# A change to a kernel

A Trainium2 kernel in Tile. Each change is traced through the code before it is run; then its result is given, and at the end why.

## The inputs

From the reference program:

~~~python
D_MODEL = 1024
BATCH = 1
SEQ = 1024
DEPTH = 1
N_HEADS_A = 4
HEAD_QK = 64
HEAD_V = 2 * HEAD_QK
ATTN_WIDTH = N_HEADS_A * HEAD_V
Q_BLOCK = 128
CONV_WIDTH = 512
CONV_KERNEL = 31
Q_COLS = N_HEADS_A * 2 * HEAD_QK
K_COLS = N_HEADS_A * 2 * HEAD_QK
V_COLS = ATTN_WIDTH
GLU_COLS = 2 * CONV_WIDTH
GATE_COLS = 2 * D_MODEL
IN_COLS = Q_COLS + K_COLS + V_COLS + GLU_COLS + GATE_COLS
D_FF = ((8 * D_MODEL + 3 * 256 - 1) // (3 * 256)) * 256
N_BUCKETS = 32
MAX_EXACT = 16
MAX_DISTANCE = 128
EPS = 1e-6
NEG_INF = -1e30
kernel_name = 'hybrid_diffattn_conformer_adaln_block'
_first_inputs = setup_inputs
_narrow_inputs = setup_inputs
~~~

The reference program's inputs, by name, type and shape:

~~~text
x: float32 [1, 1024, 1024]
c: float32 [1, 1024]
w_ada: float32 [1, 1024, 6144]
b_ada: float32 [1, 6144]
norm1_g: float32 [1, 1024]
norm2_g: float32 [1, 1024]
final_g: float32 [1024]
w_in: float32 [1, 1024, 4608]
lambda_q1: float32 [1, 64]
lambda_k1: float32 [1, 64]
lambda_q2: float32 [1, 64]
lambda_k2: float32 [1, 64]
rel_bias: float32 [32, 4]
attn_sub_g: float32 [1, 128]
w_o_attn: float32 [1, 512, 1024]
conv_w: float32 [1, 31, 512]
conv_b: float32 [1, 512]
conv_ln_g: float32 [1, 512]
conv_ln_b: float32 [1, 512]
w_o_conv: float32 [1, 512, 1024]
b_o_conv: float32 [1, 1024]
w_out: float32 [1, 1024, 1024]
w_ffn_in: float32 [1, 1024, 5632]
w_ffn_out: float32 [1, 2816, 1024]
~~~

## The kernel

This version passes the check below. Parts that the changes do not touch are left out, as marked.

~~~python
import math
from contextlib import ExitStack
from functools import partial
import concourse.bass as bass
import concourse.tile as tile
from concourse import mybir
from concourse.masks import make_identity
from concourse._compat import with_exitstack
F32 = mybir.dt.float32
F32R = mybir.dt.float32r
AF = mybir.ActivationFunctionType
ALU = mybir.AluOpType
# ... lines 13 to 15 left out
D = 1024
KD = D // P
KH = KD // 2
# ... lines 19 to 23 left out
NFF = DFF // P
# ... lines 25 to 27 left out
HB = 512
# ... lines 29 to 81 left out
O_CB = 72
O_LNG = 76
# ... lines 84 to 89 left out
def tile_hybrid_block(ctx: ExitStack, tc: tile.TileContext, xT, vecs, cvec, lamv, relb, bsel, bmask, jrev,
# ... lines 91 to 110 left out
    V, A, T, G = Engine(nc.vector), Engine(nc.scalar), Engine(nc.tensor), nc.gpsimd
# ... lines 112 to 115 left out
    wp = ctx.enter_context(tc.tile_pool(name="wp", bufs=2))
    tp = ctx.enter_context(tc.tile_pool(name="tp", bufs=4))
    sp = ctx.enter_context(tc.tile_pool(name="sp", bufs=NSLOT))
    dp = ctx.enter_context(tc.tile_pool(name="dp", bufs=1, space=bass.MemoryType.DRAM))
    def slot(name, dt=F32):
        return sp.tile([P, S], dt, tag="s4", name=name)
    def t2(name, dt=F32):
        return tp.tile([P, HB], dt, tag="t2", name=name)
# ... lines 124 to 128 left out
    def hf_sl(hf):
        return slice(hf * HB, (hf + 1) * HB)
    def split_hi(dst, src, scale=1.0):
        return A.activation(dst, src, AF.Copy, scale=scale)
    def split(hi, lo, src):
        split_hi(hi, src)
        V.tensor_tensor(out=lo, in0=src, in1=hi.bitcast(F32), op=ALU.subtract)
    def modulate(hi, lo, tmp, x, rstd, scale, shift):
        V.scalar_tensor_tensor(out=tmp, in0=x, scalar=scale, in1=rstd, op0=ALU.mult, op1=ALU.mult)
        A.activation(hi, tmp, AF.Identity, bias=shift)
        V.scalar_tensor_tensor(out=lo, in0=tmp, scalar=shift, in1=hi.bitcast(F32), op0=ALU.add, op1=ALU.subtract)
    class Weights:
        def __init__(self, src, n, name):
            self.src, self.n, self.name = src, n, name
        def load(self):
            self.raw = wp.tile([P, D], F32, tag="wraw", name=f"wr_{self.name}")
            if len(self.src.shape) == 3:
                k = self.src.shape[0]
                nc.sync.dma_start(self.raw[:, :self.n].rearrange("p (a n) -> p a n", a=k),
                                  self.src.rearrange("a p n -> p a n"))
            else:
                nc.sync.dma_start(self.raw[:, :self.n], self.src)
        def high(self):
            self.hi = wp.tile([P, D], F32R, tag="whi", name=f"wh_{self.name}")
            split_hi(self.hi[:, :self.n], self.raw[:, :self.n])
        def low(self):
            self.lo = wp.tile([P, D], F32R, tag="wlo", name=f"wl_{self.name}")
            V.tensor_tensor(out=self.lo[:, :self.n], in0=self.raw[:, :self.n], in1=self.hi.bitcast(F32)[:, :self.n],
                            op=ALU.subtract)
# ... lines 158 to 175 left out
    def sum_squares(st, m, src, n=KD, dve=False, one=False):
        sq = t2("sq")[:, 0:st.shape[-1]]
        if dve:
            last = V.tensor_tensor(out=sq, in0=src, in1=src, op=ALU.mult)
        else:
            last = A.activation(sq, src, AF.Square)
# ... lines 182 to 190 left out
    def rstd_from(pss, scale, after=None, new=None):
        if after is not None:
            table("natural_log", after)
        rs = []
        for ps in pss:
            r = (new or t2)("rstd")[:, 0:ps.shape[-1]]
            rs.append(r)
            lns = A.activation(r, ps, AF.Ln, bias=eps, scale=scale)
        with tc.issue_after(lns.ins):
            for r in rs:
                A.activation(r, r, AF.Exp, scale=-0.5)
        return rs
    def col(g, k):
        return cols[:, g * KD + k:g * KD + k + 1]
    def ada_sum(g, k, ch, run=lambda f, *a, **kw: f(*a, **kw)):
        i = g * KD + k
        run(V.tensor_tensor_reduce, out=ch, in0=ch, in1=crow, scale=1.0, scalar=bada[:, i:i + 1], op0=ALU.mult,
            op1=ALU.add, accum_out=col(g, k))
# ... lines 209 to 213 left out
    def ada_fetch(pool, tag, bufs=1):
# ... lines 215 to 229 left out
    def conv_steps(p, n):
        cv.append(u[p])
        cw = O_CW + p * CONV
        bias = vec[:, O_CB + p:O_CB + p + 1]
        def tap(s):
            return vec[:, cw + CONV - 1 - s:cw + CONV - s]
        for a in range(S - n, -1, -n):
            src = u[p]
# ... lines 238 to 270 left out
    bsum = small[:, 12:12 + KH]
# ... lines 272 to 279 left out
        V.tensor_scalar(out=bada[:, g * KD:(g + 1) * KD], in0=bada[:, g * KD:(g + 1) * KD], scalar1=1.0, scalar2=None,
                        op0=ALU.add)
# ... lines 282 to 293 left out
        return psG.tile([P, HB], F32, tag="G", name=name)
    with tc.tile_pool(name="psS", bufs=2, space=bass.MemoryType.PSUM) as psS, \
            tc.tile_pool(name="psT", bufs=2, space=bass.MemoryType.PSUM) as psT:
        def bankT(name):
            return psT.tile([P, HB], F32, tag="T", name=name)
        def rms_stat(get, dve=False):
# ... lines 300 to 318 left out
        def evac_q(ps, qk, hf):
            hs = hf_sl(hf)
            for j in range(2):
                q = qk[0][j]
                split_hi(q[rows(j), hs], ps[rows(j)], -0.125)
                V.scalar_tensor_tensor(out=q[rows(1 - j), hs], in0=ps[rows(j)], scalar=-0.125,
                                       in1=q.bitcast(F32)[rows(j), hs], op0=ALU.mult, op1=ALU.subtract)
        def evac_k(ps, qk, hf):
            hs = hf_sl(hf)
            for j in range(2):
# ... lines 329 to 331 left out
                V.tensor_tensor(out=qk[2][j][rows(j), hs], in0=ps[rows(j)], in1=kd.bitcast(F32)[rows(j), hs],
                                op=ALU.subtract)
# ... lines 334 to 336 left out
        with tc.tile_pool(name="st", bufs=2) as st:
            def xtile(k, hf):
                t = st.tile([P, HB], F32, tag="xs", name=f"xs{k}", bufs=NXB)
                nc.sync.dma_start(t, xT[k][:, hf_sl(hf)])
                return t
            def ada_load(k):
                adas.append([])
                for g in range(2):
                    ch = st.tile([P, D], F32, tag="ada", name="adac", bufs=NAD)
                    nc.sync.dma_start(ch, w_ada[g, k])
                    adas[k].append(ch)
            def wv_load(k):
                wr = st.tile([P, D], F32, tag="wvr", name="wvr", bufs=NWV)
                nc.sync.dma_start(wr.rearrange("p (a n) -> p a n", a=2), w_v[k:k + 2].rearrange("a p n -> p a n"))
                return wr
            def wv_hi(k):
                wh = slot(f"wvh{k}", F32R)
                act(split_hi, wh, wvr[k // 2])
                wvh.extend([wh[:, 0:HB], wh[:, HB:S]])
                wvs.append(wh)
            def wv_lo(k):
                wl = slot(f"wvl{k}", F32R)
                vec_(V.tensor_tensor, out=wl, in0=wvr[k // 2], in1=wvs[k // 2].bitcast(F32), op=ALU.subtract)
                wvl.extend([wl[:, 0:HB], wl[:, HB:S]])
            def wqk_load():
                for j in range(2):
                    raw = wp.tile([P, D], F32, tag="wraw", name="wqk")
                    nc.sync.dma_start(raw, w_in[j * H])
                    wqr.append(raw)
            def wqk_split(j):
                hi = wp.tile([P, D], F32R, tag="whi", name="wqkh")
                lo = wp.tile([P, D], F32R, tag="wlo", name="wqkl")
                act(split_hi, hi, wqr[j])
                vec_(V.tensor_tensor, out=lo, in0=wqr[j], in1=hi.bitcast(F32), op=ALU.subtract)
                wqk.append((hi, lo))
# ... lines 372 to 375 left out
            wvr.append(wv_load(0))
# ... lines 377 to 382 left out
            for j in range(2):
                pe(T.matmul, bcs[j], ones[0:1, :], crow[0:1, hf_sl(j)], start=True, stop=True)
# ... lines 385 to 388 left out
            for k in range(KD):
                sq = t2("sq")
                sqs.append(sq)
                act(A.activation, sq, xs[k], AF.Square)
                if k in KS:
                    j = KS.index(k)
                    act(A.activation, crow[:, hf_sl(j)], bcs[j], AF.Silu)
                if 0 < k < KD - 1:
                    vec_(V.tensor_tensor, out=sqs[0], in0=sqs[0], in1=sq, op=ALU.add)
# ... lines 398 to 404 left out
            act(A.activation, r0, ps, AF.Ln, bias=eps, scale=1.0 / D)
            act(A.activation, r0, r0, AF.Exp, scale=-0.5)
# ... lines 407 to 410 left out
            hs = hf_sl(0)
            def xn(k):
                if k < KD:
                    vec_(V.tensor_tensor, out=xs[k], in0=xs[k], in1=r0, op=ALU.mult)
            def lo0(k):
                vec_(V.tensor_tensor, out=hlo[k][:, hs], in0=xs[k], in1=hhi[k].bitcast(F32)[:, hs], op=ALU.subtract)
# ... lines 417 to 421 left out
            for k in range(KD):
                act(A.activation, xs[k], xs[k], AF.Identity, bias=col(0, k), scale=col(1, k))
# ... lines 424 to 426 left out
                if k % 2 == 0 and k + 2 < KD:
                    wvr.append(wv_load(k + 2))
# ... lines 429 to 445 left out
                vt = [(slice(t * P, (t + 1) * P), vps[t // 2][:, hf_sl(t % 2)]) for t in range(4)]
# ... lines 447 to 453 left out
                for i in range(QS[k - 1] if k else 0, QS[k]):
                    ks = slice(i * P, (i + 1) * P)
                    for j, w in enumerate(wqk):
                        mm3(gps[j], w[0][:, ks], w[1][:, ks], hhi[i][:, 0:HB], hlo[i][:, 0:HB], i == 0, i == KD - 1)
                for i in range(len(xs1), X1[k]):
                    xs1.append(xtile(i, 1))
            vf.extend(slot(f"vf{h}") for h in range(H))
            for t in range(4):
                evac_v(vps[t // 2][:, hf_sl(t % 2)], t)
# ... lines 463 to 468 left out
            for k in range(KD):
                ks = slice(k * P, (k + 1) * P)
                for j, w in enumerate(wqk):
                    mm3(gps[j], w[0][:, ks], w[1][:, ks], hhi[k][:, HB:S], hlo[k][:, HB:S], k == 0, k == KD - 1)
                for t in range(4, 8):
                    tcs = slice(t * P, (t + 1) * P)
                    mm3(vps[t // 2 - 2][:, hf_sl(t % 2)], hhi[k][:, tcs], hlo[k][:, tcs], wvh[k], wvl[k],
# ... lines 476 to 478 left out
            for t in range(4, 8):
                evac_v(vps[t // 2 - 2][:, hf_sl(t % 2)], t)
# ... lines 481 to 486 left out
        for j in range(2):
            V.tensor_tensor(out=lt[:, 2 * j, :], in0=lt[:, 2 * j, :], in1=lt[:, 2 * j + 1, :], op=ALU.mult)
            V.tensor_reduce(out=le[:, j:j + 1], in_=lt[:, 2 * j, :], axis=AX.X, op=ALU.add)
        A.activation(le, le, AF.Exp)
        V.tensor_tensor(out=nlam, in0=le[:, 0:1], in1=le[:, 1:2], op=ALU.subtract)
        V.tensor_scalar(out=nlam, in0=nlam, scalar1=LAM_INIT, scalar2=-1.0, op0=ALU.add, op1=ALU.mult)
        V.tensor_scalar(out=g08, in0=vec[:, O_SUBG:O_SUBG + 1], scalar1=(1.0 - LAM_INIT) * 2.0 ** -32, scalar2=None,
                        op0=ALU.mult)
# ... lines 495 to 502 left out
        V.tensor_tensor(out=bm[:H, 0:384], in0=bps[:H, 0:384], in1=bm[:H, 0:384], op=ALU.add)
# ... lines 504 to 516 left out
        class Proj:
            def __init__(self, col, begin, evac):
                self.begin, self.evac = begin, evac
                self.w = Weights(w_in[col], D, f"in{col}")
            def step(self, s):
# ... lines 522 to 527 left out
                mm3(self.ps, self.w.hi[:, ks], self.w.lo[:, ks], hhi[k][:, hf_sl(hf)], hlo[k][:, hf_sl(hf)],
# ... lines 529 to 531 left out
        def copy_half(ps, t, hf):
            A.activation(t[:, hf_sl(hf)], ps, AF.Copy)
# ... lines 534 to 540 left out
        def k_proj(h):
            def begin():
                qks[h].extend(k_tiles(h))
                return qks[h]
            return Proj(H + h, begin, evac_k)
        def lin_proj(p):
            def begin():
                u.append(slot(f"u{p}"))
# ... lines 549 to 555 left out
        def ga_proj(m):
            def begin():
                y.append(slot(f"y{m}"))
# ... lines 559 to 561 left out
        for h in range(H):
            work.extend([lin_proj(h), gate_proj(h)])
            work.extend([q_proj(h + 1), k_proj(h + 1)] if h < H - 1 else [ga_proj(m) for m in range(NGA)])
        pos = [0, 0]
        def project(n):
            for _ in range(n):
# ... lines 568 to 570 left out
                if i + 1 < len(work):
                    nxt = work[i + 1].w
                    if s_ == WL[0]:
                        nxt.load()
                    if s_ == WL[1]:
                        nxt.high()
                    if s_ == WL[2]:
                        nxt.low()
                work[i].step(s_)
                pos[:] = (i, s_ + 1) if s_ < 2 * KD - 1 else (i + 1, 0)
        class Softmax:
            def __init__(self, h, i, qk):
                self.h, self.i, self.qk, self.n = h, i, qk, (i + 1) * P
                st = tp.tile([P, 16], F32, tag="mn", name="mn", bufs=4)
                self.mn, self.ls = st[:, 0:4], st[:, 4:6]
# ... lines 586 to 588 left out
            def scores(self, j, ps):
                q, kd, kl = self.qk[0][j], self.qk[1][j], self.qk[2][j]
                qs = slice(self.i * P, (self.i + 1) * P)
                for c0 in range(0, self.n, HB):
                    cs = slice(c0, min(self.n, c0 + HB))
                    T.matmul(ps[:, cs], q[:, qs], kd[:, cs], start=True, stop=False)
                    T.matmul(ps[:, cs], q[:, qs], kl[:, cs], start=False, stop=True)
            def softmax(self, j, ps, e):
                mn, n, w0 = self.mn, self.n, self.w0
                init = mn[:, 2 + j:3 + j] if self.i >= 2 else 3.0e38
                V.tensor_tensor_reduce(out=ps[:, w0:n], in0=ps[:, w0:n], in1=self.bw, scale=1.0, scalar=init,
                                       op0=ALU.add, op1=ALU.min, accum_out=mn[:, j:j + 1])
                A.activation(e[:, :n], ps[:, :n], AF.Exp, bias=mn[:, j:j + 1], scale=-1.0,
                             accum_out=self.ls[:, j:j + 1])
            def run(self, j):
                mn, w0 = self.mn, self.w0
                if self.n > HB:
# ... lines 606 to 610 left out
                    self.es.append(e)
                elif j == 0:
                    pt = psS.tile([P, S], F32, tag="S", name="sc")
                    et = wt.tile([P, S], F32, tag="e", name="e", bufs=4)
                    pss = [pt[:, hf_sl(j)] for j in range(2)]
                    self.es = [et[:, hf_sl(j)] for j in range(2)]
# ... lines 617 to 623 left out
        def weights(es, ls, n):
            V.reciprocal(ls, ls)
            if n >= E2A:
                V.tensor_tensor(out=ls[:, 1:2], in0=ls[:, 1:2], in1=nlam, op=ALU.mult)
                A.activation(es[1][:, :n], es[1][:, :n], AF.Copy, scale=ls[:, 1:2])
            else:
                V.tensor_scalar(out=es[1][:, :n], in0=es[1][:, :n], scalar1=ls[:, 1:2], scalar2=nlam, op0=ALU.mult,
                                op1=ALU.mult)
            V.scalar_tensor_tensor(out=es[0][:, :n], in0=es[0][:, :n], scalar=ls[:, 0:1], in1=es[1][:, :n],
                                   op0=ALU.mult, op1=ALU.add)
            return es[0]
        def turn(jp, t, ws):
            last = t == jp
            wps = bankT("wps")
            for kb in (2 * t, 2 * t + 1):
                for qi in range(2):
# ... lines 640 to 642 left out
                    if last and kb == 2 * jp + 1:
                        c0 = 2 * P
                    T.transpose(wps[:, c0:c0 + P], ws[qi][:, kb * P:(kb + 1) * P], ident)
            n = 3 * P if last else 4 * P
            th, tl = (wt.tile([P, n], F32R, tag=f"wt{n}", name=nm, bufs=2 if last else 6) for nm in ("wth", "wtl"))
# ... lines 648 to 662 left out
        class Norm:
            sc = 2.0 ** (10 - 7 - 64)
            def __init__(self, h, hf):
                self.af = aT[h][:, hf_sl(hf)]
            def square(self):
                self.sq = t2("asq")
                A.activation(self.sq, self.af, AF.Square, scale=2.0 ** -5)
            def rsqrt(self):
# ... lines 671 to 673 left out
                A.activation(self.r, self.ps, AF.Ln, bias=eps64, scale=self.sc)
                A.activation(self.r, self.r, AF.Exp, scale=-0.5)
                self.last = A.activation(self.sq, self.r, AF.Square)
            def newton(self):
                V.scalar_tensor_tensor(out=self.sq, in0=self.ps, scalar=heps, in1=self.sq, op0=ALU.add, op1=ALU.mult)
                A.activation(self.sq, self.sq, AF.Copy, bias=1.5, scale=-0.5 * self.sc)
            def scale(self):
                V.tensor_tensor(out=self.r, in0=self.r, in1=self.sq, op=ALU.mult)
                V.scalar_tensor_tensor(out=self.r, in0=self.ps, scalar=SQ_MAX, in1=self.r, op0=ALU.is_lt, op1=ALU.mult)
                V.scalar_tensor_tensor(out=self.af, in0=self.af, scalar=g08, in1=self.r, op0=ALU.mult, op1=ALU.mult)
        conv_pool.append(wt)
# ... lines 685 to 687 left out
        for h in range(H):
            aT.append(slot(f"a{h}"))
            vh = slot(f"vh{h}", F32R)
            vl = slot(f"vl{h}", F32R)
# ... lines 692 to 702 left out
            def C_(n):
                if n and convs:
                    ntaps[0] += n
                    with tc.issue_after(V.last.ins):
# ... lines 707 to 714 left out
            def T_(jp, *ts):
                for t in ts:
                    tw.setdefault(jp, []).append(turn(jp, t, (wf[2 * jp], wf[2 * jp + 1])))
            def V_(jp):
                av_pair(h, jp, tw[jp], vh, vl)
            def W_(hf):
                split(vh[:, hf_sl(hf)], vl[:, hf_sl(hf)], vf[h][:, hf_sl(hf)])
            def Y_(hf, stage):
                if stage == 0:
                    nm[hf] = Norm(h, hf)
                (nm[hf].square, nm[hf].rsqrt, nm[hf].newton, nm[hf].scale)[stage]()
            def G_(stage):
                if stage == 0:
                    assert pos[0] > 4 * h + 1
                    with tc.issue_after(nm[0].last.ins):
# ... lines 730 to 732 left out
                else:
# ... lines 734 to 736 left out
                    G_.last = V.tensor_tensor(out=u[h], in0=u[h], in1=gts[h], op=ALU.mult)
                    if h < NCA:
                        convs.append(conv_steps(h, HB))
            steps = dict(F=F_, C=C_, S=S_, N=N_, T=T_, V=V_, W=W_, Y=Y_, G=G_)
            for x in PLAN[h].split():
                steps[x[0]](*[int(a) for a in x[1:].split(",")])
            gated = G_.last
# ... lines 744 to 746 left out
    with tc.tile_pool(name="ps2", bufs=6, space=bass.MemoryType.PSUM) as ps2, ExitStack() as fxs:
# ... lines 748 to 751 left out
        def bank(name):
            return ps2.tile([P, HB], F32, tag="B", name=name)
        conv_pool[0] = sx
        convs.extend(conv_steps(p, S) for p in range(NCA, NCV))
        class ConvNorm:
            def means(self):
# ... lines 758 to 760 left out
                for p in range(1, NCV):
                    V.tensor_tensor(out=acc, in0=cv[0] if p == 1 else acc, in1=cv[p], op=ALU.add)
                self.acc = acc
            def center(self):
                for hf in range(2):
                    ps = bankG("mu")
                    T.matmul(ps, ones, self.acc[:, hf_sl(hf)], start=True, stop=True)
                    mu = t2("mu")
                    A.activation(mu, ps, AF.Copy, scale=1.0 / (NCV * P))
                    for p in range(NCV):
                        cf = cv[p][:, hf_sl(hf)]
                        V.tensor_tensor(out=cf, in0=cf, in1=mu, op=ALU.subtract)
            def squares(self):
                self.sqs = []
                for hf in range(2):
                    for p in range(NCV):
                        sq = t2("csq")
                        self.last = A.activation(sq, cv[p][:, hf_sl(hf)], AF.Square)
                        if p:
                            V.tensor_tensor(out=self.sqs[hf], in0=self.sqs[hf], in1=sq, op=ALU.add)
                        else:
                            self.sqs.append(sq)
            def scales(self):
# ... lines 784 to 786 left out
                self.rs = rstd_from(pvs, 1.0 / (NCV * P), self.last)
            def finish(self):
                for p in range(NCV):
                    for hf in range(2):
                        cf = cv[p][:, hf_sl(hf)]
                        V.tensor_tensor(out=cf, in0=cf, in1=self.rs[hf], op=ALU.mult)
                for p in range(NCV):
                    ch, cl = slot(f"cvh{p}", F32R), slot(f"cvl{p}", F32R)
                    cacts.append((ch, cl))
                    A.activation(cv[p], cv[p], AF.Silu, bias=vec[:, O_LNB + p:O_LNB + p + 1],
                                 scale=vec[:, O_LNG + p:O_LNG + p + 1])
# ... lines 798 to 804 left out
        def ga(m, w, low):
            y.append(xslot(f"y{m}"))
            for hf in range(2):
                ps = (bankG if m == NGA else bank)("ga")
                gemm_half(ps, w, hacts, hf)
                A.activation(y[m][:, hf_sl(hf)], ps, AF.Sigmoid)
                advance(convs, CG[hf])
                if hf == 0:
                    low()
                    if m == NGA:
                        split_a(range(AS, H))
        def oa(m0, w, low):
            for i, m in enumerate((m0, m0 + 1)):
                for hf in range(2):
                    ps = bank("oa")
                    gemm_half(ps, [t[:, i * HB:(i + 1) * HB] for t in w], aacts, hf)
                    V.tensor_tensor(out=y[m][:, hf_sl(hf)], in0=ps, in1=y[m][:, hf_sl(hf)], op=ALU.mult)
                    advance(convs, CO[i])
                    if i == 0 and hf == 1:
                        low()
        def gc(m, w, low):
            sgcs.append(slot(f"sgc{m}"))
            for hf in range(2):
                f = stages.get((m, hf))
                if f == cn.finish:
                    low()
                    low = lambda: None
# ... lines 832 to 835 left out
                A.activation(sgcs[m][:, hf_sl(hf)], ps, AF.Sigmoid)
                advance(convs, CG[hf])
                if hf == 0:
                    low()
                ada_step(sx, AG[2 * m + hf], True)
        jobs = [(ga, m, Weights(w_in[GA + m], D, f"ga{m}")) for m in range(NGA, KD)]
        for m in range(0, KD, 2):
            i = [j[1] for j in jobs].index(m + 1) + 1
            jobs.insert(i + OAD if m + 2 < KD else len(jobs), (oa, m, Weights(w_oa[m:m + 2], D, f"oa{m}")))
        jobs.extend((gc, m, Weights(w_in[GA + KD + m], D, f"gc{m}")) for m in range(KD))
# ... lines 846 to 848 left out
        jobs[1][2].load()
        jobs[1][2].high()
        aacts = []
        def split_a(hs):
            for h in hs:
                aacts.append((slot(f"ah{h}", F32R), slot(f"al{h}", F32R)))
                split(*aacts[h], aT[h])
        split_a(range(AS))
        def run(jobs):
            for i, (job, m, w) in enumerate(jobs):
                nxt = jobs[i + 1] if i + 1 < len(jobs) else None
                if nxt and i:
                    nxt[2].load()
                    nxt[2].high()
                low = nxt[2].low if nxt else lambda: None
                if job == oc and m == 0:
                    in_order(OCH, (T, V))
                job(m, (w.hi, w.lo), low)
        yacts = []
        x1 = []
        h2acts = []
        def oc(m0, w, low):
            for i, m in enumerate((m0, m0 + 1)):
                yh = slot(f"yh{m}", F32R)
                yl = slot(f"yl{m}", F32R)
                yacts.append((yh, yl))
                for hf in range(2):
                    hs = hf_sl(hf)
                    sg = sgcs[m][:, hs]
                    ps = bank("oc")
                    gemm_half(ps, [t[:, i * HB:(i + 1) * HB] for t in w], cacts, hf)
                    V.scalar_tensor_tensor(out=sg, in0=ps, scalar=vec[:, O_BOC + m:O_BOC + m + 1],
                                           in1=sg, op0=ALU.add, op1=ALU.mult)
                    V.tensor_tensor(out=sg, in0=y[m][:, hs], in1=sg, op=ALU.add)
                    split(yh[:, hs], yl[:, hs], sg)
                    if i == 0 and hf == 1:
                        low()
                ada_step(sx, AO[m], OCH)
        class Norm2:
            def __init__(self, hf):
                self.hs = hf_sl(hf)
                self.one = hf == 0
            def add(self, m):
                self.sq = t2("sq")
                last = A.activation(self.sq, x1[m][:, self.hs], AF.Square)
                if m == 0:
                    self.acc = self.sq
                elif m < KD - 1 or self.one:
                    V.tensor_tensor(out=self.acc, in0=self.acc, in1=self.sq, op=ALU.add)
                if m == KD - 3:
                    self.last = last
            def stat(self):
                st = bankG("st2")
                T.matmul(st, ones, self.acc, start=True, stop=self.one)
                if not self.one:
                    T.matmul(st, ones, self.sq, start=False, stop=True)
                self.r = rstd_from([st], 1.0 / D, self.last)[0]
            def scale(self, m):
                x = x1[m][:, self.hs]
                V.scalar_tensor_tensor(out=x, in0=x, scalar=col(4, m), in1=self.r, op0=ALU.mult, op1=ALU.mult)
            def shift(self, m):
                x = x1[m][:, self.hs]
                A.activation(x, x, AF.Identity, bias=col(3, m))
            def apply(self, m):
                self.scale(m)
                self.shift(m)
        norms = [Norm2(hf) for hf in range(2)]
        x1_d = dp.tile([KD, P, S], F32, name="x1_d")
        g_d = dp.tile([NFF, P, S], F32, name="g_d")
        gs_d = dp.tile([NST * 7, P, S], F32R, name="gs_d")
        acts = {}
        fx, ada_last = [], []
        def fslot(name, dt=F32):
            return fx[0].tile([P, S], dt, tag="raw", name=name, bufs=2)
        def act_block(name, j, src):
            t = slot(f"{name}_{j}", F32R)
            acts.setdefault(name, []).append(t)
            split(t[:, :HB], t[:, HB:], src)
        def apply0(m):
            norms[0].apply(m)
            act_block("A11" if m < KH else "A12", m % KH, x1[m][:, :HB])
        def wo(i, w, low):
            hf, m = divmod(i, KD)
            hs = hf_sl(hf)
            if i == 0:
                ada_step(None, len(ada_in), OCH)
                sxs.close()
                fx.append(fxs.enter_context(tc.tile_pool(name="fx", bufs=1)))
                for _ in range(2):
                    ada_fetch(fx[0], "raw", 2)
            if hf == 0:
                x1.append(slot(f"x1_{m}"))
                nc.sync.dma_start(x1[m], xT[m])
            low()
            ps = bank("wo")
            gemm_half(ps, w, yacts, hf)
            if i == KD + WS:
                norms[0].stat()
            V.scalar_tensor_tensor(out=x1[m][:, hs], in0=ps, scalar=col(2, m), in1=x1[m][:, hs],
                                   op0=ALU.mult, op1=ALU.add)
            G.dma_start(x1_d[m][:, hs], x1[m][:, hs])
            norms[hf].add(m)
            ada_step(fx[0], AW[hf][m], OCH)
# ... lines 952 to 957 stand in the diff
                for n in range(LEAD):
                    prepare(n)
        class Pair:
            PRODUCTS = (("A11", "B11", "X"), ("S1", "T1", "Z"), ("S2", "T2", "X"), ("S4", "B22", "Z"),
                        ("S3", "T3", "X"), ("A12", "B21", "Y"), ("A22", "T4", "X"))
            n = HB
            def __init__(self, i):
                self.i = i
                self.up = i % 2 == 1
                self.f = i // 2 * 2
                self.w, self.banks, self.kept = {}, {}, {}
            def shape(self, ap):
                return ap
            def raw(self, odd):
                if odd:
                    return fx[0].tile([P, D], F32, tag="raw", name="rawu", bufs=2)
                return wp.tile([P, D], F32, tag="wraw", name="rawg")
            def load(self):
                raw = []
                for n in range(2):
                    raw.append(self.raw(self.up))
                    nc.sync.dma_start(raw[n], w_fi[self.f + n + (NFF if self.up else 0)])
                (b11, b21), (b12, b22) = ((t[:, :HB], t[:, HB:]) for t in raw)
                self.b = dict(B11=b11, B21=b21, B12=b12, B22=b22)
            def source(self, name):
                b, n = self.b, self.n
                if name == "T1":
                    self.t = fx[0].tile([P, S], F32, tag="tt", name="tt", bufs=2)
                if name[0] == "T":
                    b[name] = self.shape(self.t[:, n:2 * n] if name == "T3" else self.t[:, :n])
                    x, y = dict(T1=("B12", "B11"), T2=("B22", "T1"), T3=("B22", "B12"), T4=("B21", "T2"))[name]
                    V.tensor_tensor(out=b[name], in0=b[x], in1=b[y], op=ALU.subtract)
                return b[name]
            def prepare(self, p):
                self.low(self.high(p))
            def high(self, p):
                name = self.PRODUCTS[p][1]
                src = self.b[name] if name in self.b else self.source(name)
# ... lines 996 to 1004 stand in the diff
                return acts[name]
            def product(self, p, part=None):
                an, bn, x = self.PRODUCTS[p]
                part = part or range(self.n // P)
                if part[0] == 0:
                    self.first = x not in self.banks
                first = self.first
                if first and part[0] == 0:
                    self.banks[x] = bank("f" + x.lower())
                w = self.w[bn]
                for k in part:
                    a = self.blocks(an)[k]
                    ks = slice(k * P, (k + 1) * P)
                    ls = slice(self.n + k * P, self.n + (k + 1) * P)
                    mm3(self.banks[x], w[:, ks], w[:, ls], a[:, :HB], a[:, HB:], first and k == 0,
                        k == self.n // P - 1, skip_group_check=not first)
            def keep(self, name, x):
                self.kept[name] = t2("kept" + name)
                A.activation(self.kept[name], self.banks[x], AF.Copy)
            def out(self, hf, n, x, kept=None):
                sg = hidden[self.f + n] = hidden.get(self.f + n) or slot(f"g{self.f + n}")
                sg, ps = sg[:, hf_sl(hf)], self.banks[x]
                if not self.up:
                    if kept:
                        V.tensor_tensor(out=sg, in0=ps, in1=self.kept[kept], op=ALU.add)
                    A.activation(sg, sg if kept else ps, AF.Silu)
                    return
                if kept:
                    t = self.kept[kept]
                    V.tensor_tensor(out=t, in0=ps, in1=t, op=ALU.add)
                    ps = t
                V.tensor_tensor(out=sg, in0=ps, in1=sg, op=ALU.mult)
            def evacuate(self, p):
                if p == 0:
                    self.keep("a", "X")
                elif p == 1:
                    self.keep("c", "Z")
                elif p == 2:
                    self.keep("b", "X")
                elif p == 3:
                    self.out(0, 1, "Z", "b")
                elif p == 4:
                    self.out(1, 1, "X", "c")
                    self.store(1)
                elif p == 5:
                    self.out(0, 0, "Y", "a")
                else:
                    self.out(1, 0, "X")
                    self.store(0)
            def store(self, n):
                f = self.f + n
                if self.up and f // 2 not in STR and f < NFF - 2:
                    G.dma_start(g_d[f], hidden[f])
        class Group(Pair):
# ... lines 1059 to 1065 left out
            def load(self):
                b = []
                for n in range(2):
                    raw = self.raw(self.up)
                    c0 = 2 * P * STR[0] + self.g * 2 * self.n
                    nc.sync.dma_start(raw[:, :2 * self.n], w_fo[self.m + n][:, c0:c0 + 2 * self.n])
                    t = raw[:, :2 * self.n].rearrange("p (a h n) -> p h a n", h=2, n=P)
                    b.append((t[:, 0], t[:, 1]))
                (b11, b21), (b12, b22) = b
                self.b = dict(B11=b11, B21=b21, B12=b12, B22=b22)
            def blocks(self, name):
                return gacts[self.g][name]
            def evacuate(self, p):
                hf, n, x = self.OUT[p]
                t = x1[self.m + n][:, hf_sl(hf)]
                V.scalar_tensor_tensor(out=t, in0=self.banks[x], scalar=col(5, self.m + n), in1=t, op0=ALU.mult,
                                       op1=ALU.add)
        def g_steps(i):
            a11, a21 = (hidden[2 * i][:, hf_sl(hf)] for hf in range(2))
            a12, a22 = (hidden[2 * i + 1][:, hf_sl(hf)] for hf in range(2))
            def step(name, src, x=None, y=None, op=ALU.subtract):
                def f():
                    t = src
                    if x is not None:
                        t = src if src is not None else t2("gs1")
                        V.tensor_tensor(out=t, in0=x, in1=y, op=op)
                    if name in ("A11", "S1", "S4"):
                        b = slot("gst", F32R)
                    else:
                        b = fx[0].tile([P, D], F32R, tag="wb", name="gstw", bufs=NWB - 4)
                    split_hi(b[:, :HB], t)
                    def rest():
                        V.tensor_tensor(out=b[:, HB:], in0=t, in1=b[:, :HB].bitcast(F32), op=ALU.subtract)
                        G.dma_start(gs_d[(i - STR[0]) * 7 + GB.index(name)], b)
                    return rest
                return f
            return [step("A12", a12), step("A22", a22), step("A11", a11), step("S1", None, a21, a22, ALU.add),
                    step("S3", a21, a11, a21), step("S2", a11, a22, a21), step("S4", a12, a12, a11)]
        hidden = {}
        pairs = [Pair(i) for i in range(NFF)]
        order = [(pairs[j], p) for p in (0, 5, 1, 2, 3, 4, 6) for j in range(2)]
        order += [(g, p) for g in pairs[2:] for p in range(7)]
        nblock, nfx = [0], [NWB - 4]
        def weight_block():
            n = nblock[0] % (nfx[0] + 4)
            nblock[0] += 1
            if n < nfx[0]:
                return fx[0].tile([P, D], F32R, tag="wb", name="wb", bufs=NWB - 4)
            return wp.tile([P, D], F32R, tag="whi" if n % 2 else "wlo", name="wbp")
# ... lines 1115 to 1124 stand in the diff
                    if 0 <= i - k < KH:
# ... lines 1126 to 1144 stand in the diff
            split_hi(t[:, :HB], src)
# ... lines 1146 to 1163 stand in the diff
        in_order(True, (T, V, A))
        for m in range(WA[KD], KD):
            apply0(m)
        two = pairs[:2]
        V.tensor_tensor(out=bsum, in0=cols[:, 3 * KD:3 * KD + KH], in1=cols[:, 3 * KD + KH:4 * KD], op=ALU.add)
        def products(p):
            for k in range(KH):
                for g in two:
                    g.product(p, (k,))
        def evacuations(p):
# ... lines 1174 to 1210 stand in the diff
        evacuations(6)
        prepare(16)
        nprep = 17
        gacts = {}
        x1 = []
        ORDER = [a for a, b, x in Pair.PRODUCTS]
        wanted = [(g, name, k) for g in range(NST // GP) for name in ORDER for k in range(GP)]
        def fetch_blocks(group, n):
            while n and wanted and wanted[0][0] == group:
                n -= 1
                g, name, k = wanted.pop(0)
                if GP * ORDER.index(name) + k in ((2, 3), (3, 4), (5, 6))[g]:
                    t = fx[0].tile([P, D], F32R, tag="wb", name="gbw", bufs=NWB - 4)
                else:
                    t = slot("gb", F32R)
                nc.gpsimd.dma_start(t, gs_d[(g * GP + k) * 7 + GB.index(name)])
                gacts.setdefault(g, {}).setdefault(name, []).append(t)
        def x1r():
            x1.append(slot(f"x1r{len(x1)}"))
            with tc.issue_after(T.last.ins):
                nc.sync.dma_start(x1[-1], x1_d[len(x1) - 1])
        seq = pairs + [Group(i) for i in range(NST // GP * KD // 2)]
        order += [(g, p) for g in seq[NFF:] for p in range(7)]
        late = []
        for n, (g, p) in enumerate(order):
            if n < 14:
                continue
            i = n // 7
            first = i < NFF
            if p == (1 if first else 3) and i + 2 < len(seq):
                seq[i + 2].load()
            g.product(p)
            if first and g.up and p == 4 and g.i // 2 in STR:
                late = g_steps(g.i // 2)
            lows = []
            for _ in range(2):
                if nprep < len(order) and nprep <= n + (LEAD if n < 16 else LEAD - 1 if nprep < 7 * NFF else LEAD2):
                    nfx[0] = NWB - 6 if nprep < 7 * NFF else 2
                    h = order[nprep][0]
                    lows.append(partial(h.low, h.high(order[nprep][1])))
                    nprep += 1
            if late:
                lows.append(late.pop(0)())
            g.evacuate(p)
            for f in lows:
                f()
            if first:
                if not g.up and p == 5 and ada_todo and g.i >= 4:
                    (c, k), ch = ada_todo.pop(0), slot("ada2")
                    nc.sync.dma_start(ch, w_ada[c, k])
                    ada_last.append((c, k, ch))
# ... lines 1262 to 1269 left out
            else:
                if p in (3, 5) and len(x1) < KD:
                    x1r()
                if i == NFF + 1 and p < 2:
                    with tc.issue_after(T.last.ins):
                        G.dma_start(g_d[NFF - 2 + p], hidden[NFF - 2 + p])
# ... lines 1276 to 1280 left out
        def fetch(f):
            raw = slot(f"gl{f}", F32R)
            nc.sync.dma_start(raw.bitcast(F32), g_d[f])
            return raw
        def g_split(f, raw):
            hi = slot(f"gh{f}", F32R)
# ... lines 1287 to 1293 left out
        for q in range(0, KD, S // (n * P)):
            nm = S // (n * P)
            lo = slot("fol", F32R)
            hi = slot("foh", F32R)
            raw = wp.tile([P, D], F32, tag="wraw", name="for")
# ... lines 1299 to 1302 left out
            for i in range(nm):
                wl.append((hi[:, i * n * P:(i + 1) * n * P], lo[:, i * n * P:(i + 1) * n * P]))
        parts = (slice(0, HB), slice(HB, HB + HB // 2), slice(HB + HB // 2, S))
# ... lines 1306 to 1310 left out
        def end(hs, engine):
            sums = rest if hs == parts[-1] else [accs[hs]]
            for i, t in enumerate(sums):
                T.matmul(stf[hs], ones, t, start=(i == 0 and not rest), stop=(i == len(sums) - 1))
            r = rstd_from([stf[hs]], 1.0 / D, lasts[hs], fslot if hs != parts[-1] else None)[0]
            for m in range(KD):
                t = x1[m][:, hs]
                if weighted(hs, m):
                    engine.tensor_tensor(out=t, in0=t, in1=r, op=ALU.mult)
                else:
                    V.scalar_tensor_tensor(out=t, in0=t, scalar=fg(m), in1=r, op0=ALU.mult, op1=ALU.mult)
                (nc.scalar if m % 2 and hs == parts[-1] else nc.sync).dma_start(outT[m][:, hs], t)
        for i, hs in enumerate(parts):
            nt = hs.stop - hs.start
            stf[hs] = bankG("stf")[:, 0:nt]
            one = hs != parts[-1]
            for m in range(KD):
                ps = bank("fo")[:, 0:nt]
                for k, (ah, al) in enumerate(g_acts):
                    ks = slice(k * P, (k + 1) * P)
                    mm3(ps, wl[m][0][:, ks], wl[m][1][:, ks], ah[:, hs], al[:, hs], k == 0, k == n - 1)
                    if not one and m == KD - 1 and k == 1:
                        T.matmul(stf[hs], ones, accs[hs], start=True, stop=False)
                if i and m == EP:
                    end(parts[i - 1], G)
                t = x1[m][:, hs]
                V.scalar_tensor_tensor(out=t, in0=ps, scalar=col(5, m), in1=t, op0=ALU.mult, op1=ALU.add)
                final = KD - 1 if one else KD - NL - 1
                sq = t2("sq")[:, 0:nt] if m else bank("acc")[:, 0:nt]
                if one or m < KD - 1:
                    sqi = A.activation(sq, t, AF.Square)
                else:
                    V.tensor_tensor(out=sq, in0=t, in1=t, op=ALU.mult)
                if m == 0:
                    accs[hs] = sq
                elif one or m < KD - NL:
                    acc = sq if m == final else accs[hs]
                    V.tensor_tensor(out=acc, in0=accs[hs], in1=sq, op=ALU.add)
                    accs[hs] = acc
                else:
                    rest.append(sq)
                if m == (KD - 3 if one else KD - 2):
                    lasts[hs] = sqi
                if weighted(hs, m):
                    A.activation(t, t, AF.Copy, scale=fg(m))
# ... lines 1356 to 1371 left out
def kernel(x, c, w_ada, b_ada, norm1_g, norm2_g, final_g, w_in, lambda_q1, lambda_k1, lambda_q2, lambda_k2,
# ... lines 1373 to 1393 left out
    wada = np.ascontiguousarray(np.transpose(w_ada[0])).reshape(6, KD, P, D)
    wv = np.ascontiguousarray(w_in[0][:, 1024:1536]).reshape(KD, P, HB)
# ... lines 1396 to 1404 left out
    for n, a in named:
        arrays[f"in_{n}"] = a
        args.append(nc.dram_tensor(f"in_{n}", a.shape, mybir.dt.from_np(a.dtype), kind="ExternalInput").ap())
# ... lines 1408 to 1412 left out
    return np.ascontiguousarray(np.transpose(oT.reshape(D, S))).reshape(1, S, D)
~~~

## The check

Each version is built for the chip and then run in the instruction-level simulator with its race detector on. The run must end, and the outputs must be finite and agree with the reference within bounds. A version can fail by a data race, a semaphore race, a deadlock, NaN or inf, wrong values, a read of memory that it has not written, or a refusal by the build. The simulator fills memory that was never written with NaN and refuses most reads of bytes that still belong to an earlier tile. Tile gives a tile its slot at its first write; tiles of one tag take their slots in the order in which the code first writes them, while other ready work may be reordered; a deadlock over slots is found when the kernel is built.

## Change 1, to the kernel above

~~~diff
--- before.py
+++ after.py
@@ -952,6 +952,9 @@
             if hf:
                 for j in range(WA[m], WA[m + 1]):
                     apply0(j)
+            if i == 2 * KD - 1:
+                for j in range(KH - 1):
+                    weigh22(j)
             if i == 2 * KD - 2:
                 pairs[0].load()
                 pairs[1].load()
@@ -996,9 +999,13 @@
                 w = self.w[name] = weight_block()
                 split_hi(self.shape(w[:, :self.n]), src)
                 return w, src
-            def low(self, part):
+            def low(self, part, dma=False):
                 w, src = part
                 n = self.n
+                if dma:
+                    A.activation(w[:, n:2 * n], w[:, :n].bitcast(F32), AF.Copy, scale=-1.0)
+                    G.dma_start(w[:, n:2 * n], src, accum_op=ALU.add)
+                    return
                 V.tensor_tensor(out=self.shape(w[:, n:2 * n]), in0=src, in1=self.shape(w[:, :n].bitcast(F32)),
                                 op=ALU.subtract)
             def blocks(self, name):
@@ -1115,10 +1122,10 @@
         def prepare(n):
             if n < len(order):
                 order[n][0].prepare(order[n][1])
-        def both(*ns):
+        def both(*ns, dma=False):
             parts = [(order[n][0], order[n][0].high(order[n][1])) for n in ns]
             for g, part in parts:
-                g.low(part)
+                g.low(part, dma)
         def staged(*stages):
             for i in range(KH + len(stages) - 1):
                 for k, f in enumerate(stages):
@@ -1126,19 +1133,47 @@
                         f(i - k)
         def new_block(name):
             acts[name] = [None] * KH
-        sums1 = {}
+        wide, sums1, a22s = [], [], []
+        def weigh22(j):
+            if not wide:
+                wide.extend(slot(f"su{i}") for i in range(KH))
+                for i in range(KH):
+                    sums1.append(wide[i // 2][:, hf_sl(i % 2)])
+                    a22s.append(wide[KH // 2 + i // 2][:, hf_sl(i % 2)])
+            A.activation(a22s[j], x1[KH + j][:, HB:], AF.Copy, scale=col(4, KH + j))
+        def weigh1(j):
+            V.scalar_tensor_tensor(out=sums1[j], in0=x1[j][:, HB:], scalar=col(4, j), in1=a22s[j], op0=ALU.mult,
+                                   op1=ALU.add)
         def scale1(j):
-            for m in (j, KH + j):
-                norms[1].scale(m)
+            if j == KH - 1:
+                weigh1(j)
+            t = sums1[j]
+            V.tensor_tensor(out=t, in0=t, in1=norms[1].r, op=ALU.mult)
             acts["S1"][j] = slot(f"S1_{j}", F32R)
-            t = sums1[j] = two[j % 2].t[:, HB:]
-            V.tensor_tensor(out=t, in0=x1[j][:, HB:], in1=x1[KH + j][:, HB:], op=ALU.add)
             A.activation(acts["S1"][j][:, :HB], t, AF.Identity, bias=bsum[:, j:j + 1])
-            for m in (j, KH + j):
-                norms[1].shift(m)
         def low1(j):
             t = acts["S1"][j]
             V.scalar_tensor_tensor(out=t[:, HB:], in0=sums1[j], scalar=bsum[:, j:j + 1],
+                                   in1=t[:, :HB].bitcast(F32), op0=ALU.add, op1=ALU.subtract)
+        def sum2(j):
+            t = sums1[j]
+            V.scalar_tensor_tensor(out=t, in0=t, scalar=bsum[:, j:j + 1], in1=x1[j][:, :HB], op0=ALU.add,
+                                   op1=ALU.subtract)
+            high("S2", j, t)
+        def sum3(j):
+            norms[1].scale(j)
+            a21 = x1[j][:, HB:]
+            V.scalar_tensor_tensor(out=a21, in0=x1[j][:, :HB], scalar=col(3, j), in1=a21, op0=ALU.subtract,
+                                   op1=ALU.subtract)
+            high("S3", j, a21)
+        def sum22(j):
+            t = a22s[j]
+            V.tensor_tensor(out=t, in0=t, in1=norms[1].r, op=ALU.mult)
+            acts["A22"][j] = slot(f"A22_{j}", F32R)
+            A.activation(acts["A22"][j][:, :HB], t, AF.Identity, bias=col(3, KH + j))
+        def low22(j):
+            t = acts["A22"][j]
+            V.scalar_tensor_tensor(out=t[:, HB:], in0=a22s[j], scalar=col(3, KH + j),
                                    in1=t[:, :HB].bitcast(F32), op0=ALU.add, op1=ALU.subtract)
         def high(name, j, src):
             t = acts[name][j] = slot(f"{name}_{j}", F32R)
@@ -1146,18 +1181,10 @@
         def low(name, j, src):
             t = acts[name][j]
             V.tensor_tensor(out=t[:, HB:], in0=src, in1=t[:, :HB].bitcast(F32), op=ALU.subtract)
-        def sums(j):
-            a11, a21, a22 = x1[j][:, :HB], x1[j][:, HB:], x1[KH + j][:, HB:]
-            V.tensor_tensor(out=a21, in0=a11, in1=a21, op=ALU.subtract)
-            V.tensor_tensor(out=a11, in0=a22, in1=a21, op=ALU.subtract)
-            high("S2", j, a11)
         def sum4(j):
             a12 = x1[KH + j][:, :HB]
-            V.tensor_tensor(out=a12, in0=a12, in1=x1[j][:, :HB], op=ALU.subtract)
+            V.tensor_tensor(out=a12, in0=a12, in1=sums1[j], op=ALU.subtract)
             high("S4", j, a12)
-        def blocks(name, get):
-            new_block(name)
-            staged(lambda j: high(name, j, get(j)), lambda j: low(name, j, get(j)))
         jobs += [(oc, m, Weights(w_oc[m:m + 2], D, f"oc{m}")) for m in range(0, KD, 2)]
         jobs.extend((wo, i, Weights(w_out[i % KD], D, f"wo{i}")) for i in range(2 * KD))
         run(jobs)
@@ -1174,37 +1201,43 @@
             for g in two:
                 g.evacuate(p)
         both(6, 7, 8, 9)
+        for j in range(KH - 1):
+            weigh1(j)
+        for t in ("T3", "T4"):
+            for g in two:
+                g.source(t)
+        pairs[2].load()
+        pairs[3].load()
         two[0].product(0)
         norms[1].stat()
+        weigh22(KH - 1)
         two[1].product(0)
-        evacuations(0)
+        both(10, 11, dma=True)
         new_block("S1")
         for g in two:
             g.product(5)
         staged(scale1, low1)
+        evacuations(0)
         products(1)
         new_block("S2")
-        staged(sums, lambda j: low("S2", j, x1[j][:, :HB]))
+        staged(sum2, lambda j: low("S2", j, sums1[j]))
         evacuations(5)
         evacuations(1)
         products(2)
         new_block("S4")
         staged(sum4, lambda j: low("S4", j, x1[KH + j][:, :HB]))
+        both(12, 13, dma=True)
         evacuations(2)
         products(3)
-        for t in ("T3", "T4"):
-            for g in two:
-                g.source(t)
-        pairs[2].load()
-        pairs[3].load()
-        both(10, 11)
-        blocks("S3", lambda j: x1[j][:, HB:])
+        new_block("S3")
+        staged(sum3, lambda j: low("S3", j, x1[j][:, HB:]))
         evacuations(3)
         for g in two:
             g.product(4)
-        both(12, 13)
-        blocks("A22", lambda j: x1[KH + j][:, HB:])
-        evacuations(4)
+        two[0].evacuate(4)
+        new_block("A22")
+        staged(sum22, low22)
+        two[1].evacuate(4)
         for g in two:
             g.product(6)
         both(14, 15)
~~~

### Trace

1. The hunks in order.
 - `wo`: at `i == 2 * KD - 1`, `weigh22(0..2)` writes tag-`s4` tiles from `x1[4..6][:, HB:]`.
 - `low`: a `dma` form writes the negated high half on ScalarE, then issues an accumulating DMA into the F32R weight block.
 - `both`: passes `dma` on.
 - Sums: new `wide`, `sums1`, `a22s` (four `s4` tiles cut into eight [128, 512] halves), with `weigh22`, `weigh1`, `sum2`, `sum3`, `sum22`, `low22`. `scale1` and `sum4` are rewritten; `sums` and `blocks` are removed.
 - Schedule: T3/T4 sources and the loads of `pairs[2]`, `pairs[3]` move up; both(10, 11) and both(12, 13) move and use DMA; `evacuations(0)` moves behind S1; S3 and A22 read `norms[1].r`; evacuation 4 is split around A22.

2. Names and first writes. `weigh22` is defined before `run(jobs)`, so `wo` can call it. At i = 15 (hf = 1, m = 7), j = 0, 1, 2 read `x1[4]`, `x1[5]`, `x1[6]`, whose second halves were written at i = 12, 13, 14. `x1[7]` is left to `weigh22(KH - 1)` after the run. `weigh1(0..2)` follows the run, and `weigh1(3)` runs inside `scale1(3)`, after `a22s[3]` is written. Every half is therefore written before it is read. `ada_step(fx[0], AW[hf][m], OCH)` stands ahead of the call, and no ada step stands between it and the older readers of `col(4, ·)`. Nothing unwritten is found here.

3. Is the algebra kept? `sums1` is x21·c4 + x22·c4; times r plus `bsum` it gives A21 + A22 = S1. `sum2` forms t + bsum − A11 = S2 in place, after `low1` has read t. `sum4` forms A12 − S2. `sum3` scales x21 and computes (A11 − col3) − x21·c4·r = A11 − A21; A11 in `x1[j][:, :HB]` is no longer overwritten. `sum22` plus `low22` give A22 with shift `col(3, KH + j)`. The values agree with the seven products.

4. Does `t` survive? `source("T3")` fills `t[:, n:2 * n]`, 512 to 1023, and T4 overwrites `t[:, :n]`, which held T2. The order pairs index 6, 7 with p = 2 (T2), 8, 9 with p = 3 (B22), 10, 11 with T3 and 12, 13 with T4. both(6, 7, 8, 9) has already read T2, and `sums1` no longer uses `t[:, HB:]` as scratch. The raw B tiles are last read by these sources, so the loads of `pairs[2]` and `pairs[3]` follow their last readers. This closes.

5. Weight blocks: both(6..9) in the passing order keeps ten blocks unread. Moving both(10, 11) behind both `product(0)` calls means blocks 0 and 1 have had their readers, so ten again suffice. both(12, 13) comes after products 5, 1 and 2. The rotation order 10, 11, 12, 13 is unchanged.

6. Accumulating DMA: `G.dma_start(w[:, n:2 * n], src, accum_op=ALU.add)` goes on the GpSimd queue, from F32 to F32R. The Trainium skill's page on DMA ties both accumulate and cast to the software path, and GpSimd is that path. It warns that a second access of the same bytes must wait for the semaphore. The prior ScalarE write and the later matmul both name `w`, and Tile orders declared accesses. Whether accumulate and cast may be joined in one DMA the Trainium skill does not say; no fault is shown by the lines.

7. `s4` slots: the yacts have their last matmul at i = 15, before `wide` in code. At S4 the live set is about x1 8, A11/A12 8, wide 4, S1 4, S2 4, hidden 1, with each S4 tile following the release of one x1. The old S3 stage held x1 8 plus 20 blocks plus two hidden. The totals are close to each other, and `x1[4..7]` now die earlier. NSLOT is left out, so this gives no finding.

8. Tag `t2`: `tp` has `bufs=4`, and `t2` always uses `tag="t2"`. Who holds these slots? `self.r = rstd_from([st], 1.0 / D, self.last)[0]` passes no `new`, so r is a `t2` tile. `keep` also does `self.kept[name] = t2("kept" + name)`, for each of two pairs. Formerly r was last read in `scale1`. Now `sum3` reads it through `norms[1].scale(j)`, and `sum22` reads it as `in1=norms[1].r`, after `two[0].evacuate(4)`.

9. Count by hand, with `acc` and `sq` dead after `stat`.
 - After `stat`: r, 1 slot.
 - `evacuations(0)`: keepa for pair 0 and pair 1, 3 slots.
 - `evacuations(5)`: `out(0, 0, "Y", "a")` consumes both, back to 1.
 - `evacuations(1)`: keptc twice, 3 slots: r, c0, c1.
 - `evacuations(2)`: keptb of pair 0 is the fourth slot; keptb of pair 1 needs a fifth.
 In the old order r was gone by this point, and c0, c1, b0, b1 filled exactly four.

10. Can any of the four be released before b1 is written? keptc is read by `evacuate(4)`, which needs product 4, which reads S3. keptb of pair 0 is read by `evacuate(3)`. r is read last by `sum22`. All of these stand after the keepb of pair 1. That copy, `A.activation(self.kept[name], self.banks[x], AF.Copy)`, is on ScalarE, and `in_order(True, (T, V, A))` was called ahead of this section.

11. Could reordering rescue it? The body of `in_order` is left out, but its call names T, V and A. With ScalarE in order, the S3 splits (`high("S3", j, a21)`) stand behind the blocked copy. `low("S3", ...)` on VectorE needs those splits, and `sum22` on VectorE stands behind them. c0 and c1 need product 4 on S3, so they wait as well. Pair 0's `evacuate(3)` would free b0, but its `out` writes through VectorE from bank Z of product 3. Does that run earlier and hand b0's slot over? For Pair 0 (`up` False), `V.tensor_tensor(out=sg, in0=ps, in1=self.kept[kept], ...)` needs only product 3, on S4 and B22.

12. Following that escape: product 3 reads S4, whose splits precede `evacuations(2)` on ScalarE, and the Z banks were freed by keepc. On VectorE, however, `staged(sum3, ...)` precedes `evacuations(3)`, and its low stage for j = 0 waits for the S3_0 split, which stands behind b1's copy on ScalarE. The addition that would free b0 is therefore blocked too. The cycle closes: b1's copy waits for a `t2` slot; every slot waits for VectorE or for product 4; these wait for the S3 split; the split waits behind b1's copy.

13. Weighing: the values, first writes and weight blocks trace cleanly, and the DMA form is only uncertain. The fifth `t2` tile arises on the one fixed order and depends on no unseen constant, since `bufs=4` is printed. The forecast is that the build finds a slot deadlock at the second pair's keepb.

Verdict before the run: it deadlocks (chance of passing: 5 in 100).

### Result

The version deadlocked.

~~~text
DeadlockException: Deadlock detected!
Tile rawg_5953 (needed by I-5954, InstDMACopy from kernel.py::982) is waiting for a slot of tag 'wraw' of pool 'wp' (bufs=2); all of that tag's slots are held by rawg_5598, rawg_5600.
Tile rawu_6088 (needed by I-6089, InstDMACopy from kernel.py::982) is waiting for a slot of tag 'raw' of pool 'fx' (bufs=2); all of that tag's slots are held by rawu_5602, rawu_5604.
Tile keptb_5796 (needed by I-5797, InstActivation from kernel.py::101) is waiting for a slot of tag 't2' of pool 'tp' (bufs=4); all of that tag's slots are held by keptb_5794, keptc_5742, keptc_5744, rstd_5623.
If the tiles on a line above must be live at the same time, raise bufs= for their tag or give some of them another tag.
  line 1442, in kernel: with tile.TileContext(nc) as tc:
~~~

## Trying a fix

Step 9 found it: keptb_5796 is pair 1's copy, the fifth claimant of tag t2 (bufs=4), held by keptb_5794, keptc_5742, keptc_5744 and rstd_5623. The raw tiles wait downstream. Needed: storage outside t2; the consumed T3 halves of the first two pairs supply it.

~~~diff
--- before.py
+++ after.py
@@ -1027,5 +1027,5 @@
                         k == self.n // P - 1, skip_group_check=not first)
             def keep(self, name, x):
-                self.kept[name] = t2("kept" + name)
+                self.kept[name] = self.t[:, HB:] if name == "b" and self.i < 2 else t2("kept" + name)
                 A.activation(self.kept[name], self.banks[x], AF.Copy)
             def out(self, hf, n, x, kept=None):
~~~

Tag t2 then peaks at three: rstd and two keptc. T3's last readers are issued by both(10, 11, dma=True), before keptb; T4 occupies the other half. evacuations(3) consumes keptb before both(14, 15) claims the next tt tile. No space is added. Copying into the tile waits for the T3 DMA, which needs nothing later. The remaining risk is the accumulating DMA into F32R and the left-out slot counts, which the deadlock could have hidden. Chance of passing: 77 in 100.

The patched version passed the check.

The run confirms that moving two `keptb` copies out of tag `t2` removes the deadlock, and that the hidden slot counts and the accumulating DMA hold for the check; the patched version was not run on a chip. The patch cures the fault for the check and undoes no part of the change. It gives up a little freedom: each copy waits for the T3 DMA, and its `tt` tile stays held until evacuation 3.

## Why change 1 failed

When all slots of a tag are held, the next tile of that tag gets one only after a holder has had its last use; the message and the printed `bufs=4` show the rule at work. Before the change, `scale1` held the last read of `norms[1].r`, ahead of `evacuations(2)`, so the two c and two b copies filled the tag exactly. The new reads in `sum3` and `sum22` took that protection away.

On a chip. The build stops while the instructions are being ordered, so no program exists and nothing reaches a chip.

The trace in hindsight. The forecast was right, and steps 8 to 10 decided it: the count of five live `t2` tiles agrees with the message name for name. Step 7 is false in "plus two hidden": before the old S3 stage only `evacuations(5)` had written `hidden[0]`, and `evacuations(3)` came afterwards, so one. Its "each S4 tile following the release of one x1" is false too: `high("S4", j, a12)` writes the tile while `low` has yet to read that x1. Step 12's "the Z banks were freed by keepc" is false: `x not in self.banks` makes product 3 accumulate into the same bank. Steps 11 and 12 rest on the left-out body of `in_order`, step 7 on `NSLOT`. Step 6's doubt is settled for the simulator, since the patched version keeps the accumulating DMA and passed.

To carry over. When a reordering moves the last read of a tile past new tiles of its tag, recount the live tiles at each first write against `bufs`, then check whether any holder's reader can run before the waiting write.
